# A change to a kernel

A Trainium2 kernel in Tile for eight cores. Each change is traced through the code before it is run; then its result is given, and at the end why.

## The inputs

From the reference program:

~~~python
D_MODEL = 1024
BATCH = 1
SEQ = 1024
DEPTH = 1
DEC_BATCH = 1
DEC_SEQ = 2048
PAST_LEN = 128
D_MIX = 2 * D_MODEL
D_FOURIER = D_MIX // 4
N_FGROUPS = 8
F_GROUP = D_FOURIER // N_FGROUPS
D_SSM = D_MIX - D_FOURIER
HEAD_DIM = 64
N_HEADS = D_SSM // HEAD_DIM
N_BC_GROUPS = 4
HEADS_PER_GROUP = N_HEADS // N_BC_GROUPS
D_STATE = 128
D_CONV = 5
CONV_PAD = D_CONV // 2
CONV_DIM = D_SSM + 2 * N_BC_GROUPS * D_STATE
CHUNK = 128
D_PLE = 256
D_IN_PROJ = 2 * D_FOURIER + D_SSM + CONV_DIM + 2 * N_HEADS
EPS = 1e-6
kernel_name = 'hybrid_fnet_ssd_bidir_encoder'
_drawn_inputs = setup_float32
def setup_float32(seed: int = 0) -> dict:
    key = jax.random.key(0)
    ks = jax.random.split(key, 20)
    nrm = jax.random.normal
    return {
        'x_prompt': nrm(ks[0], (BATCH, SEQ, D_MODEL), jnp.float32),
        'x_sample': nrm(ks[1], (DEC_BATCH, DEC_SEQ, D_MODEL), jnp.float32),
        'p_prompt': nrm(ks[2], (DEPTH, BATCH, SEQ, D_PLE), jnp.float32),
        'p_sample': nrm(ks[3], (DEPTH, DEC_BATCH, DEC_SEQ, D_PLE), jnp.float32),
        'norm_w': 1.0 + 0.02 * nrm(ks[4], (DEPTH, D_MODEL), jnp.float32),
        'w_in': nrm(ks[5], (DEPTH, D_MODEL, D_IN_PROJ), jnp.float32) * D_MODEL ** -0.5,
        'w_fmix': nrm(ks[6], (DEPTH, N_FGROUPS, F_GROUP, F_GROUP), jnp.float32) * F_GROUP ** -0.5,
        'conv_w': nrm(ks[7], (DEPTH, D_CONV, CONV_DIM), jnp.float32) * D_CONV ** -0.5,
        'conv_b': 0.02 * nrm(ks[8], (DEPTH, CONV_DIM), jnp.float32),
        'a_log_f': jnp.log(jax.random.uniform(ks[9], (DEPTH, N_HEADS), jnp.float32, 1.0, 16.0)),
        'a_log_b': jnp.log(jax.random.uniform(ks[10], (DEPTH, N_HEADS), jnp.float32, 1.0, 16.0)),
        'dt_bias_f': _dt_bias(ks[11]),
        'dt_bias_b': _dt_bias(ks[12]),
        'd_skip': 1.0 + 0.1 * nrm(ks[13], (DEPTH, N_HEADS), jnp.float32),
        'ssd_norm_w': 1.0 + 0.02 * nrm(ks[14], (DEPTH, D_SSM), jnp.float32),
        'w_out': nrm(ks[15], (DEPTH, D_MIX, D_MODEL), jnp.float32) * D_MIX ** -0.5,
        'w_ple_in': nrm(ks[16], (DEPTH, D_PLE, D_MODEL), jnp.float32) * D_PLE ** -0.5,
        'w_ple_gate': nrm(ks[17], (DEPTH, D_MODEL, D_MODEL), jnp.float32) * D_MODEL ** -0.5,
        'final_norm_w': 1.0 + 0.02 * nrm(ks[18], (D_MODEL,), jnp.float32),
    }
def setup_float32(seed=0):
    import zlib
    import numpy as np
    out = dict(_drawn_inputs(seed))
    spreads = {}
    factors = {'norm_w': 3.143,
     'conv_b': 9.105,
     'ssd_norm_w': 16.015,
     'final_norm_w': 8.399,
     'd_skip': 8.0}
    for name, (base, spread) in spreads.items():
        noise = np.random.default_rng([zlib.crc32(name.encode()), seed]).standard_normal(out[name].shape)
        drawn = base * np.exp(spread * noise) if base else spread * noise
        out[name] = __import__('jax').numpy.asarray(drawn.astype(out[name].dtype))
    for name, factor in factors.items():
        out[name] = (out[name] * factor).astype(out[name].dtype)
    return out
def setup_inputs():
    return {k: jnp.asarray(v).astype(jnp.bfloat16) for k, v in setup_float32(0).items()}
~~~

## The kernel

This version passes the check below. Parts that the changes do not touch are left out, as marked.

~~~python
import numpy as np
import ml_dtypes
import concourse.bass as bass
import concourse.tile as tile
from concourse import mybir
BF = mybir.dt.bfloat16
F32 = mybir.dt.float32
ACTF = mybir.ActivationFunctionType
ALU = mybir.AluOpType
PSUM = bass.MemoryType.PSUM
EPS = 1e-6
ALLC = [list(range(8))]
def input_shard_spec():
    return {}
def _consts(nc):
# ... lines 16 to 19 left out
    masks = nc.inline_tensor(m.astype(bf), name="c_masks")
# ... lines 21 to 33 left out
    return masks, dft, dftp, chan
def kernel(tc, ins, outs):
    nc = tc.nc
    V, S, G, T = nc.vector, nc.scalar, nc.gpsimd, nc.tensor
# ... lines 38 to 42 left out
    es = ExitStack()
    with es:
        const = es.enter_context(tc.sbuf_pool(name="const", bufs=1))
        ov = es.enter_context(tc.sbuf_pool(name="ov", bufs=1))
        work = es.enter_context(tc.sbuf_pool(name="work", bufs=2))
        psA = es.enter_context(tc.psum_pool(name="psA", bufs=2))
        psB = es.enter_context(tc.psum_pool(name="psB", bufs=2))
        psC = es.enter_context(tc.psum_pool(name="psC", bufs=2))
        psD = es.enter_context(tc.psum_pool(name="psD", bufs=2))
        KB = 1024
        W = ov.tile([128, 8, 774], BF, name="W", offset=56 * KB)
        win = ins["w_in"]
        xTs = {}
        def load_xT(o, b):
            xT = ov.tile([128, 8, 512], BF, name="xT", bufs=2, offset=69 * KB)
            nc.sync.dma_start_transpose(out=xT[:], in_=o.x[0, b * 512:(b + 1) * 512, :])
            xTs[o.q, b] = xT
        xtoks = {}
        def load_xtok(o, b, eng=None):
            for i in range(4):
                xt = xtoks[o.q, b, i] = const.tile([128, 1024], BF, name="xtok", bufs=4)
                (eng or nc.sync).dma_start(out=xt[:], in_=o.x[0, b * 512 + i * 128:b * 512 + (i + 1) * 128, :])
        def wseg(eng, o, n, src):
            eng.dma_start(out=W[:, :, o:o + n],
                          in_=win[0, :, bass.ds(src, n)].rearrange("(k p) n -> p k n", p=128))
        class Q:
            pass
        qs = []
        for q, (xn, pn, N, si) in enumerate(seqs):
            o = Q()
            o.x, o.p, o.N, o.nch, o.nb, o.q = ins[xn], ins[pn], N, N // 128, N // 512, q
            qs.append(o)
        P, M = qs
        normw = const.tile([128, 8], BF, name="normw")
        normwf = const.tile([128, 8], F32, name="normwf")
        masks = const.tile([128, 6, 128], BF, name="masks")
        U, LO, SUF, PRE, ID, ONE = [masks[:, i, :] for i in range(6)]
        nh = const.tile([128, 4], F32, name="nh")
        def wscale(lo, hi):
            for k in range(8):
                V.tensor_scalar(W[:, k, lo:hi], W[:, k, lo:hi], normwf[:, k:k + 1], None, ALU.mult)
        def load_start():
            load_xT(M, 0)
            nc.scalar.dma_start(out=normw[:], in_=ins["norm_w"][0, :].rearrange("(k p) -> p k", p=128),
                                allow_slow_non_contiguous=True)
            load_xtok(M, 0, nc.scalar)
            wseg(nc.scalar, 0, 128, 2560 + 192 * pid)
            nc.scalar.dma_start(out=masks[:], in_=c_masks[:])
            wseg(nc.sync, 128, 64, 2560 + 128 + 192 * pid)
            wseg(nc.sync, 192, 64, 512 + 64 * pid)
            wseg(nc.sync, 256, 128, 4096 + 128 * grp)
            wseg(nc.sync, 384, 128, 4608 + 128 * grp)
            wseg(nc.sync, 512, 192, 1024 + 192 * pid)
            wseg(nc.sync, 704, 64, 64 * pid)
            wseg(nc.sync, 768, 3, 5120 + 3 * pid)
            wseg(nc.sync, 771, 3, 5144 + 3 * pid)
            V.tensor_copy(normwf[:], normw[:])
            G.memset(nh[:], -0.5)
            wscale(0, 128)
            wscale(128, 256)
            wscale(256, 384)
            wscale(384, 512)
            wscale(512, 774)
        dtb = Aneg = dsk = cwT = cbr = diag = Gm = None
        def setup2():
            nonlocal dtb, Aneg, dsk, cwT, cbr, diag
            cwr = const.tile([5, 448], BF, name="cwr")
            cw = ins["conv_w"]
            cb = ins["conv_b"]
            csegs = [(0, 192, 192 * pid), (192, 128, 1536 + 128 * grp), (320, 128, 2048 + 128 * grp)]
            cbr = const.tile([1, 448], BF, name="cbr")
            for o, n, src in csegs:
                G.dma_start(out=cwr[:, o:o + n], in_=cw[0, :, bass.ds(src, n)])
                G.dma_start(out=cbr[:, o:o + n], in_=cb[0:1, bass.ds(src, n)])
            cwT = const.tile([128, 4, 6], F32, name="cwT")
            diag = const.tile([128, 4, 5, 128], BF, name="diag")
            for i, (o, n) in enumerate([(0, 128), (128, 64), (192, 128), (320, 128)]):
                pt = psB.tile([128, 2, 8], BF, tag="b", name="pt_cw")
                T.transpose(pt[0:n, 0, 0:5], cwr[:, o:o + n], masks[0:5, 4, 0:5])
                T.transpose(pt[0:n, 1, 0:1], cbr[:, o:o + n], masks[0:1, 4, 0:1])
# ... lines 123 to 129 stand in the diff
                            in_=ins[nm][0:1, bass.ds(3 * pid, 3)].partition_broadcast(128))
            dtb = const.tile([128, 6], F32, name="dtb")
            V.tensor_copy(dtb[:], hv[:, 0:6])
            Aneg = const.tile([128, 6], F32, name="Aneg")
            S.activation(Aneg[:], hv[:, 6:12], ACTF.Exp)
            V.tensor_scalar(Aneg[:], Aneg[:], -1.0, None, ALU.mult)
            dsk = const.tile([128, 3], F32, name="dsk")
            V.tensor_copy(dsk[:], hv[:, 12:15])
        def setup3():
            nonlocal Gm
            wf = const.tile([64, 64], BF, name="wf")
            G.dma_start(out=wf[:], in_=ins["w_fmix"][0, bass.ds(pid, 1), :, :].rearrange("o c d -> (o c) d"))
            chan = const.tile([64, 128], BF, name="chan")
            G.dma_start(out=chan[:], in_=c_chan[:])
            pg = psB.tile([128, 128], F32, tag="b", name="pg")
            T.matmul(pg[64:128, 0:64], chan[:, 0:64], wf[:], start=True, stop=True)
            T.matmul(pg[64:128, 64:128], chan[:, 64:128], wf[:], start=True, stop=True)
            Gm = const.tile([128, 2, 4, 256], BF, name="Gm")
            lay = [[(0, 1), (0, 1), (1, 1), (1, 1)], [(0, 1), (1, 1), (1, 1), (0, -1)],
                   [(0, 1), (0, -1), (1, 1), (1, -1)], [(0, 1), (1, -1), (1, 1), (0, 1)]]
            for q, N in enumerate((1024, 2048)):
                for c in range(4):
                    for i, (w, sg) in enumerate(lay[c]):
                        S.mul(Gm[64:128, q, c, 64 * i:64 * i + 64], pg[64:128, 64 * w:64 * w + 64],
                                        float(sg) / float(np.sqrt(N)))
        dft = ov.tile([128, 4, 4, 2, 512], BF, name="dft", offset=0)
        dftp = const.tile([128, 4, 2, 2, 256], BF, name="dftp")
        wple = const.tile([128, 2, 1024], BF, name="wple")
        ssw = const.tile([128, 16], BF, name="ssw")
        fnw = const.tile([128, 1024], BF, name="fnw")
        L = {}
        def load_dft():
            for c in range(4):
                nc.sync.dma_start(out=dft[:, c], in_=c_dft[:, c])
            nc.sync.dma_start(out=dftp[:], in_=c_dftp[:])
        def load_small():
            G.memset(ssw[:], 1.0)
            snv = ins["ssd_norm_w"][0, :].rearrange("(r f) -> f r", f=192)
            sswv = ssw[:].rearrange("p (r two) -> p r two", two=2)
            nc.sync.dma_start(out=sswv[:, :, 0], in_=snv[0:128, :], allow_slow_non_contiguous=True)
            nc.sync.dma_start(out=sswv[0:64, :, 1], in_=snv[128:192, :], allow_slow_non_contiguous=True)
            nc.sync.dma_start(out=wple[:], in_=ins["w_ple_in"][0].rearrange("(k p) n -> p k n", p=128))
            nc.sync.dma_start(out=fnw[:], in_=ins["final_norm_w"][:].unsqueeze(0).partition_broadcast(128))
        def load_wout():
            wout = L["wout"] = ov.tile([128, 16, 1024], BF, name="wout", offset=0)
            wo = ins["w_out"]
            for r in range(8):
                b = 512 + 192 * r
                nc.sync.dma_start(out=wout[:, 2 * r, :], in_=wo[0, b:b + 128, :])
                nc.sync.dma_start(out=wout[0:64, 2 * r + 1, :], in_=wo[0, b + 128:b + 192, :])
                nc.sync.dma_start(out=wout[64:128, 2 * r + 1, :], in_=wo[0, 64 * r:64 * r + 64, :])
        def load_wgate():
            wgate = L["wgate"] = ov.tile([128, 8, 1024], BF, name="wgate", offset=32 * KB)
            nc.sync.dma_start(out=wgate[:], in_=ins["w_ple_gate"][0].rearrange("(k p) n -> p k n", p=128))
        for o in qs:
            q, N = o.q, o.N
            off = 32 * KB
            def big(shape, dt, name, nbytes):
                nonlocal off
                if q == 0:
                    return const.tile(shape, dt, name=name)
                t = ov.tile(shape, dt, name=name, offset=off)
                off += nbytes
                return t
            o.C = big([128, N], BF, f"C{q}", 2 * N)
            o.u = big([128, N + 4], BF, f"u{q}", 2 * N + 64)
            o.sz = big([128, o.nch, 256], BF, f"sz{q}", 512 * o.nch)
            o.Sb = big([128, o.nch, 192], BF, f"Sb{q}", 384 * o.nch)
            V.memset(o.u[:, 0:2], 0.0)
            V.memset(o.u[:, N + 2:N + 4], 0.0)
            o.dt = const.tile([128, o.nch, 6], F32, name=f"dt{q}")
            o.a = const.tile([128, o.nch, 6], BF, name=f"a{q}")
            o.ey = const.tile([128, o.nch, 6], F32, name=f"ey{q}")
            o.dec = const.tile([128, o.nch, 6], F32, name=f"dec{q}")
# ... lines 204 to 232 stand in the diff
                S.copy(dst, src)
            pend.clear()
        def in_proj(o, b):
            rstd, rrow = o.rs[b]
            xT = xTs[o.q, b]
            pr = o.pr[b] = const.tile([128, 3, 516], BF, name="projr", bufs=3)
            if b == 0:
                V.memset(pr[:, :, 0:2], 0.0)
            else:
                G.tensor_copy(pr[:, :, 0:2], o.pr[b - 1][:, :, 512:514])
            if b == o.nb - 1:
                V.memset(pr[:, :, 514:516], 0.0)
            for t in range(4):
                pp = psA.tile([128, 512], F32, tag="a", name="pp")
                for k in range(8):
# ... lines 248 to 255 stand in the diff
                for k in range(8):
                    T.matmul(pp[:], xT[:, k, i * 128:(i + 1) * 128], W[:, k, 512:774], start=(k == 0), stop=(k == 7))
# ... lines 258 to 267 stand in the diff
                pc = psB.tile([128, 512], F32, tag="b", name="pc")
                for k in range(5):
                    T.matmul(pc[:], diag[:, 2 + t, k, :], pr[:, 1 + t, k:k + 512],
                             start=(k == 0), stop=(k == 4))
                if t == 0:
                    o.B[b] = work.tile([128, 512], BF, name="Bc")
                    dst = o.B[b][:]
# ... lines 275 to 280 stand in the diff
                pc = psB.tile([128, 192], F32, tag="b", name="pcx")
                T.matmul(pc[:], masks[0:1, 5, :], cbr[:, 0:192], start=True, stop=False, skip_group_check=True)
                for k in range(5):
                    T.matmul(pc[:, 0:128], pr[:, 0, i * 128 + k:i * 128 + k + 128], diag[:, 0, k, :],
                             start=False, stop=(k == 4), skip_group_check=True)
                for k in range(5):
# ... lines 287 to 293 stand in the diff
                hs = slice(3 * d, 3 * d + 3)
                T.matmul(pd[:, 0, :, hs], m_in, o.a[:, cs, hs], start=True, stop=True, skip_group_check=True)
                T.matmul(pd[:, 1, :, hs], m_ex, o.a[:, cs, hs], start=True, stop=True, skip_group_check=True)
            T.matmul(pd[:, 2], ONE, o.a[:, cs, :], start=True, stop=True, skip_group_check=True)
            S.activation(o.ey[:, cs, :], pd[:, 0], ACTF.Exp)
            S.activation(o.dec[:, cs, :], pd[:, 2], ACTF.Exp)
            wgt = work.tile([128, 4, 2, 6], BF, name="wgt")
            S.activation(wgt[:, :, 1, :], pd[:, 1], ACTF.Exp)
            V.tensor_tensor(wgt[:, :, 1, :], wgt[:, :, 1, :], o.dt[:, cs, :], ALU.mult)
            V.tensor_copy(wgt[:, :, 0, :], o.dt[:, cs, :])
            pb = psB.tile([128, 4, 128], BF, tag="b", name="pb")
            for i in range(4):
                c = b * 4 + i
                T.transpose(pb[:, i, :], o.B[b][:, i * 128:(i + 1) * 128], ID)
            Bt = work.tile([128, 4, 128], BF, name="Bt")
            S.copy(Bt[:], pb[:])
            pcb = psC.tile([128, 4, 128], F32, tag="c", name="pcb")
            for i in range(4):
                c = b * 4 + i
                T.matmul(pcb[:, i, :], o.B[b][:, i * 128:(i + 1) * 128], o.C[:, c * 128:(c + 1) * 128],
                         start=True, stop=True)
            cbm = work.tile([128, 4, 2, 128], BF, name="cbm")
            V.tensor_tensor(cbm[:], pcb[:].unsqueeze(2).to_broadcast([128, 4, 2, 128]),
                            masks[:, 0:2, :].unsqueeze(1).to_broadcast([128, 4, 2, 128]), ALU.mult)
# ... lines 318 to 333 stand in the diff
                V.tensor_tensor(GG[:], E[:].unsqueeze(1).to_broadcast([128, 2, 3, 128]),
                                cbm[:, i].unsqueeze(2).to_broadcast([128, 2, 3, 128]), ALU.mult)
                XX = work.tile([128, 2, 6, 64], BF, name="XX")
                xsv = o.xs[b][:, i, :].rearrange("p (h d) -> p h d", h=3)
                V.tensor_tensor(XX[:].rearrange("p v (d h) e -> p (v d) h e", d=2),
                                xsv.unsqueeze(1).to_broadcast([128, 4, 3, 64]),
                                wgt[:, i].rearrange("p v (d h) -> p (v d) h", d=2).unsqueeze(3).to_broadcast([128, 4, 3, 64]),
# ... lines 341 to 349 stand in the diff
                    for d in range(2):
                        T.matmul(py[:, 64 * h:64 * h + 64], GG[:, d, h, :], XX[:, 0, 3 * d + h, :],
                                 start=False, stop=(d == 1), skip_group_check=True)
                yd = o.ysend[:, c, 0:192]
                if c == 0:
# ... lines 355 to 362 stand in the diff
                if c < o.nch - 1:
                    for h in range(3):
                        hs = slice(64 * h, 64 * h + 64)
                        V.scalar_tensor_tensor(o.hf[:, hs], o.hf[:, hs], o.dec[:, c, h:h + 1], pS[:, hs],
                                               ALU.mult, ALU.add)
                    o.Hf = work.tile([128, 192], BF, name="Hf")
# ... lines 369 to 385 stand in the diff
            for c in range(4):
                for kh in range(nkt // 2):
                    pz = psB.tile([128, 2, 256], F32, tag="b", name="pz")
                    for kt in range(2):
                        s0 = 2 + c + 512 * (2 * kh + kt)
                        T.matmul(pz[:, kt], o.u[64:128, s0:s0 + 509:4], Gm[64:128, o.q, c, :], start=True, stop=True)
                    if (c + kh) % 2:
                        S.copy(Z[:, c, 2 * kh:2 * kh + 2, :], pz[:])
                    else:
                        V.tensor_copy(Z[:, c, 2 * kh:2 * kh + 2, :], pz[:])
        def fourierK(o):
            nkt = o.N // 512
            Z = o.Z
            tab = dft if nkt == 4 else dftp
            for j in range(nkt):
                pf = psB.tile([128, 256], F32, tag="b", name="pf")
                for half in range(2):
                    lst = [(c, kt, s) for c in ((0, 2), (1, 3))[half] for kt in range(nkt) for s in range(2)]
                    for n, (c, kt, s) in enumerate(lst):
                        k0 = 128 * j
                        T.matmul(pf[:, 128 * half:128 * half + 128],
                                 tab[:, c, kt, s, k0:k0 + 128],
                                 Z[:, c, kt, 128 * s:128 * s + 128],
# ... lines 409 to 418 stand in the diff
            if c == o.nch - 1:
                V.tensor_copy(o.hb[:], o.Sb[:, c, :])
            else:
                for h in range(3):
                    hs = slice(64 * h, 64 * h + 64)
                    V.scalar_tensor_tensor(o.hb[:, hs], o.hb[:, hs], o.dec[:, c, 3 + h:4 + h], o.Sb[:, c, hs],
# ... lines 425 to 430 stand in the diff
                hstep(o, hi - 1)
                hstep(o, hi - 2)
            for c in range(hi - 1, lo - 1, -1):
                ys = o.ysend[:, c, 0:192]
                hstep(o, c - 2)
                if c < o.nch - 1:
                    po = psD.tile([128, 3, 64], F32, tag="d", name="po")
                    T.matmul(po[:].rearrange("p h d -> p (h d)"), o.C[:, c * 128:(c + 1) * 128],
                             o.Hb.pop(c)[:], start=True, stop=True)
                    t = work.tile([128, 3, 64], BF, name="tb")
# ... lines 441 to 446 stand in the diff
                S.activation(sqs[:], o.ysend[:, c, 0:192], ACTF.Square,
                             accum_out=o.ysend[:, c, 256:258].bitcast(F32))
        def a2a(o, half, rnd):
            if rnd == 1:
                Y = work.tile([128, 8, 258], BF, name="Y", bufs=1)
            else:
                Y = ov.tile([128, 8, 258], BF, name="YA", offset=64 * KB)
            with tc.collective(replica_groups=ALLC, shared_outs=[Y[:]], sems=1) as cc:
                (recv,) = cc.sems
                inc = cc.remote_dma_broadcast_einops(Y[:].bitcast(mybir.dt.int32), o.ysend[:, 8 * half:8 * half + 8, :].bitcast(mybir.dt.int32), remote_sem=recv,
                                                     rearrange="R p S f -> S p R f")
                cc.wait_inc(recv, 16, acquire=[Y[:]])
            return Y
        def body(late, o, half, Y):
            wout, wgate = L["wout"], L["wgate"]
            xr = ov.tile([128, 1024], BF, name="xr", offset=83 * KB)
            row = (8 * half + pid) * 128
            nc.sync.dma_start(out=xr[:], in_=o.x[0, bass.ds(row, 128), :])
            pr = late.tile([128, 256], BF, name="pr", bufs=1)
            nc.sync.dma_start(out=pr[:], in_=o.p[0, 0, bass.ds(row, 128), :])
            sv = Y[:, :, 256:258].bitcast(F32).rearrange("p (g t) o -> p g (t o)", t=2)
            gs = late.tile([128, 4], F32, name="gs")
            V.tensor_tensor(gs[:], sv[:, :, 0], sv[:, :, 1], ALU.add)
            V.tensor_scalar(gs[:], gs[:], 1.0 / 384, EPS, ALU.mult, ALU.add)
# ... lines 471 to 476 stand in the diff
                for i in range(4):
                    kk = q4 * 4 + i
# ... lines 479 to 484 stand in the diff
                T.transpose(pt[:, i, :], pr[:, 128 * i:128 * i + 128], ID)
            S.copy(pT[:], pt[:])
            h = ov.tile([128, 1024], F32, name="h", offset=73 * KB)
            hb = ov.tile([128, 1024], BF, name="hbf", tag="hbf", offset=79 * KB)
            for n in range(2):
                ns = slice(512 * n, 512 * n + 512)
                ph = psA.tile([128, 512], F32, tag="a", name="ph")
                for k in range(16):
# ... lines 493 to 498 stand in the diff
                for i in range(4):
# ... lines 500 to 505 stand in the diff
                pg2 = psA.tile([128, 512], F32, tag="a", name="pg2")
                for k in range(8):
                    T.matmul(pg2[:], hT[:, k, :], wgate[:, k, ns], start=(k == 0), stop=(k == 7))
                gt = ov.tile([128, 512], F32, name="gt", offset=81 * KB)
                S.activation(gt[:], pg2[:], ACTF.Tanh, scale=0.5)
                pl = psC.tile([128, 512], F32, tag="c", name="pl")
                for k in range(2):
                    T.matmul(pl[:], pT[:, k, :], wple[:, k, ns], start=(k == 0), stop=(k == 1))
# ... lines 514 to 526 stand in the diff
                (recv,) = cc.sems
                cc.remote_dma_broadcast_einops(og_t[:], om[:], remote_sem=recv, repeat="R p f -> S p R f")
# ... lines 529 to 591 stand in the diff
~~~

## The check

Each version is built for the chip and then run in the instruction-level simulator with its race detector on. The run must end, and the outputs must be finite and agree with the reference within bounds. A version can fail by a data race, a semaphore race, a deadlock, NaN or inf, wrong values, a read of memory that it has not written, or a refusal by the build. The simulator fills memory that was never written with NaN and refuses most reads of bytes that still belong to an earlier tile. Tile gives a tile its slot at its first write; tiles of one tag take their slots in the order in which the code first writes them, while other ready work may be reordered; a deadlock over slots is found when the kernel is built.

## Change 1, to the kernel above

~~~diff
--- before.py
+++ after.py
@@ -123,7 +123,7 @@
                 V.tensor_copy(cwT[0:n, i, 0:5], pt[0:n, 0, 0:5])
                 V.tensor_copy(cwT[0:n, i, 5:6], pt[0:n, 1, 0:1])
                 for k in range(5):
-                    G.tensor_scalar(diag[0:n, i, k, 0:n], masks[0:n, 4, 0:n], cwT[0:n, i, k:k + 1], None, ALU.mult)
+                    V.tensor_scalar(diag[0:n, i, k, 0:n], masks[0:n, 4, 0:n], cwT[0:n, i, k:k + 1], None, ALU.mult)
             hv = const.tile([128, 15], BF, name="hv")
             for i, nm in enumerate(["dt_bias_f", "dt_bias_b", "a_log_f", "a_log_b", "d_skip"]):
                 G.dma_start(out=hv[:, 3 * i:3 * i + 3],
@@ -204,29 +204,34 @@
             o.hf = const.tile([128, 192], F32, name=f"hf{q}")
             o.hb = const.tile([128, 192], F32, name=f"hb{q}")
             o.ysend = const.tile([128, o.nch, 258], BF, name=f"ys{q}")
-            o.B, o.xs, o.pr, o.rs = {}, {}, {}, {}
+            o.B, o.xs, o.pr, o.rs, o.R = {}, {}, {}, {}, {}
         def sq1(o, b, i):
             if i == 0:
                 o.rs[b] = work.tile([128, 4], F32, name="ss", bufs=3)
             xt = xtoks.pop((o.q, b, i))
             S.activation(xt[:], xt[:], ACTF.Square, accum_out=o.rs[b][:, i:i + 1])
-        def rfin(o, b):
+        def rfin_a(o, b):
             ss = o.rs[b]
             rstd = work.tile([128, 4], F32, name="rstd", bufs=4)
             V.tensor_scalar(rstd[:], ss[:], 1.0 / 1024, EPS, ALU.mult, ALU.add)
             G.tensor_tensor(rstd[:], rstd[:], nh[:, 0:4], ALU.pow)
+            rb = work.tile([128, 4, 128], BF, name="rb", bufs=1)
+            for i in range(4):
+                V.tensor_scalar(rb[:, i, :], ONE, rstd[:, i:i + 1], None, ALU.mult)
+            o.rs[b] = (rstd, rb)
+        def rfin_b(o, b):
+            rstd, rb = o.rs[b]
             rp = psC.tile([128, 512], F32, tag="c", name="rp")
             for i in range(4):
-                rb = work.tile([128, 128], BF, name="rb")
-                V.tensor_scalar(rb[:], ONE, rstd[:, i:i + 1], None, ALU.mult)
-                T.matmul(rp[:, i * 128:(i + 1) * 128], rb[:], ID, start=True, stop=True)
-            rrow = const.tile([128, 512], F32, name="rrow", bufs=3)
+                T.matmul(rp[:, i * 128:(i + 1) * 128], rb[:, i, :], ID, start=True, stop=True)
+            rrow = const.tile([128, 512], F32, name="rrow", bufs=2)
             S.copy(rrow[:], rp[:])
             o.rs[b] = (rstd, rrow)
         def stats(o, b):
             for i in range(4):
                 sq1(o, b, i)
-            rfin(o, b)
+            rfin_a(o, b)
+            rfin_b(o, b)
         pend = []
         def flush():
             for dst, src in pend:
@@ -248,8 +253,9 @@
                     T.matmul(pp[:], W[:, k, t * 128:(t + 1) * 128], xT[:, k, :], start=(k == 0), stop=(k == 7))
                 dst = o.u[:, 2 + b * 512:2 + (b + 1) * 512] if t == 1 else pr[:, max(0, t - 1), 2:514]
                 V.tensor_tensor(dst, pp[:], rrow[:], ALU.mult)
-            if b > 0:
-                G.tensor_copy(o.pr[b - 1][:, :, 514:516], pr[:, :, 2:4])
+                if t == 3 and b > 0:
+                    G.tensor_copy(o.pr[b - 1][:, :, 514:516], pr[:, :, 2:4])
+                yield 1
             for i in range(4):
                 c = b * 4 + i
                 pp = psA.tile([128, 262], F32, tag="a", name="ppt")
@@ -258,10 +264,12 @@
                 S.activation(o.sz[:, c, :], pp[:, 0:256], ACTF.Silu, scale=rstd[:, i:i + 1])
                 flush()
                 V.scalar_tensor_tensor(o.dt[:, c, :], pp[:, 256:262], rstd[:, i:i + 1], dtb[:], ALU.mult, ALU.add)
+                yield 1
             cs = slice(b * 4, b * 4 + 4)
             S.activation(o.dt[:, cs, :], o.dt[:, cs, :], ACTF.Softplus)
             V.tensor_tensor(o.a[:, cs, :], o.dt[:, cs, :],
                             Aneg[:].unsqueeze(1).to_broadcast([128, 4, 6]), ALU.mult)
+            yield 1
         def conv(o, b):
             pr = o.pr[b]
             for t in range(2):
@@ -275,6 +283,7 @@
                 else:
                     dst = o.C[:, b * 512:(b + 1) * 512]
                 S.activation(dst, pc[:], ACTF.Silu, bias=cwT[:, 2 + t, 5:6])
+                yield 1
             o.xs[b] = work.tile([128, 4, 192], BF, name="xs")
             for i in range(4):
                 c = b * 4 + i
@@ -287,7 +296,13 @@
                     T.matmul(pc[:, 128:192], o.u[0:64, c * 128 + k:c * 128 + k + 128], diag[0:64, 1, k, 0:64],
                              start=False, stop=(k == 4), skip_group_check=True)
                 S.activation(o.xs[b][:, i, :], pc[:], ACTF.Silu)
-        def intra(o, b, nxt=None):
+                yield 1
+        def mkR(o, c):
+            R = o.R[c] = work.tile([128, 2, 3, 128], BF, name="R", bufs=3)
+            for d, m in enumerate((U, LO)):
+                G.tensor_tensor(R[:, d], m.unsqueeze(1).to_broadcast([128, 3, 128]),
+                                o.a[:, c, 3 * d:3 * d + 3].unsqueeze(2).to_broadcast([128, 3, 128]), ALU.mult)
+        def intra(o, b, nxt=None, fill=None):
             cs = slice(b * 4, b * 4 + 4)
             pd = psC.tile([128, 3, 4, 6], F32, tag="c", name="pd")
             for d, (m_in, m_ex) in enumerate([(U, SUF), (LO, PRE)]):
@@ -318,16 +333,13 @@
             Es = {}
             def expo(i):
                 c = b * 4 + i
-                R = work.tile([128, 2, 3, 128], BF, name="R")
-                for d, m in enumerate((U, LO)):
-                    G.tensor_tensor(R[:, d], m.unsqueeze(1).to_broadcast([128, 3, 128]),
-                                    o.a[:, c, 3 * d:3 * d + 3].unsqueeze(2).to_broadcast([128, 3, 128]), ALU.mult)
+                R = o.R.pop(c)
                 pse = psC.tile([128, 3, 128], F32, tag="c", name="pse")
                 T.matmul(pse[:], SUF, R[:, 0], start=True, stop=False)
                 T.matmul(pse[:], PRE, R[:, 1], start=False, stop=True)
                 E = Es[i] = work.tile([128, 3, 128], BF, name="E", bufs=3)
                 S.activation(E[:], pse[:], ACTF.Exp)
-            def chunk(i):
+            def chunk_a(i):
                 c = b * 4 + i
                 E = Es[i]
                 GG = work.tile([128, 2, 3, 128], BF, name="GG")
@@ -341,9 +353,15 @@
                                 ALU.mult)
                 xsD = work.tile([128, 3, 64], BF, name="xsD")
                 G.tensor_tensor(xsD[:], xsv, dsk[:].unsqueeze(2).to_broadcast([128, 3, 64]), ALU.mult)
+                return GG, XX, xsD
+            def chunk_b(i, GG, XX, xsD):
+                c = b * 4 + i
                 pS = psD.tile([128, 384], F32, tag="d", name="pS")
                 T.matmul(pS[:], Bt[:, i, :], XX[:, 1].rearrange("p h d -> p (h d)"), start=True, stop=True)
                 pend.append((o.Sb[:, c, :], pS[:, 192:384]))
+                if c > 0:
+                    po = psC.tile([128, 3, 64], F32, tag="c", name="pof")
+                    T.matmul(po[:].rearrange("p h d -> p (h d)"), o.C[:, c * 128:(c + 1) * 128], o.Hf[:], start=True, stop=True)
                 py = psD.tile([128, 192], F32, tag="d", name="py")
                 T.matmul(py[:], ID, xsD[:].rearrange("p h d -> p (h d)"), start=True, stop=False, skip_group_check=True)
                 for h in range(3):
@@ -355,8 +373,6 @@
                     V.memset(o.hf[:], 0.0)
                     S.copy(yd, py[:])
                 else:
-                    po = psC.tile([128, 3, 64], F32, tag="c", name="pof")
-                    T.matmul(po[:].rearrange("p h d -> p (h d)"), o.C[:, c * 128:(c + 1) * 128], o.Hf[:], start=True, stop=True)
                     t = work.tile([128, 3, 64], BF, name="tf")
                     V.tensor_tensor(t[:], po[:], o.ey[:, c, 0:3].unsqueeze(2).to_broadcast([128, 3, 64]), ALU.mult)
                     V.tensor_tensor(yd, py[:], t[:].rearrange("p h d -> p (h d)"), ALU.add)
@@ -369,17 +385,22 @@
                     V.tensor_copy(o.Hf[:], o.hf[:])
             expo(0)
             for i in range(4):
+                if b * 4 + i + 2 < o.nch:
+                    mkR(o, b * 4 + i + 2)
                 if i < 3:
                     expo(i + 1)
                     flush()
-                chunk(i)
-                if nxt and i == 0:
-                    sq1(*nxt, 0)
-                    sq1(*nxt, 1)
-                if nxt and i in (1, 2):
-                    sq1(*nxt, i + 1)
-                if nxt and i == 2:
-                    rfin(*nxt)
+                t3 = chunk_a(i)
+                if fill:
+                    fill(i)
+                chunk_b(i, *t3)
+                if nxt and i < 2:
+                    sq1(*nxt, 2 * i)
+                    sq1(*nxt, 2 * i + 1)
+                if nxt and i == 1:
+                    rfin_a(*nxt)
+            if nxt:
+                rfin_b(*nxt)
         def fourierZ(o):
             nkt = o.N // 512
             Z = o.Z = const.tile([128, 4, nkt, 256], BF, name="Z", tag="Z")
@@ -409,10 +430,11 @@
                                  start=(n == 0), stop=(n == len(lst) - 1), skip_group_check=True)
                 ri = work.tile([128, 128], F32, name="ri")
                 S.copy(ri[:], pf[:, 128:256])
-                yy = work.tile([128, 4, 64], F32, name="yy")
+                yy = work.tile([128, 4, 64], F32, name="yy", bufs=1)
                 V.tensor_tensor(yy[:, 0:2].rearrange("p a b -> p (a b)"), pf[:, 0:128], ri[:], ALU.add)
                 V.tensor_tensor(yy[:, 2:4].rearrange("p a b -> p (a b)"), pf[:, 0:128], ri[:], ALU.subtract)
                 V.tensor_tensor(o.ysend[:, j::nkt, 192:256], yy[:], o.sz[:, j::nkt, 192:256], ALU.mult)
+                yield 1
         def hstep(o, c):
             if c <= 0:
                 return
@@ -425,6 +447,10 @@
                                            ALU.mult, ALU.add)
             o.Hb[c - 1] = work.tile([128, 192], BF, name="Hb", bufs=4)
             G.tensor_copy(o.Hb[c - 1][:], o.hb[:])
+        def run(g, n=1000):
+            for _ in range(n):
+                if next(g, None) is None:
+                    break
         def outputs(o, hi, lo):
             if hi == o.nch:
                 o.Hb = {}
@@ -441,6 +467,7 @@
                     V.tensor_tensor(t[:], po[:], o.ey[:, c, 3:6].unsqueeze(2).to_broadcast([128, 3, 64]), ALU.mult)
                     V.tensor_tensor(ys, ys, t[:].rearrange("p h d -> p (h d)"), ALU.add)
                 G.tensor_tensor(ys, ys, o.sz[:, c, 0:192], ALU.mult)
+                yield 1
         def sumsq(o, half):
             for c in range(8 * half, 8 * half + 8):
                 sqs = work.tile([128, 192], BF, name="sqs")
@@ -471,6 +498,7 @@
             G.tensor_tensor(gs[:], gs[:], nh[:, 0:4], ALU.pow)
             for r in range(8):
                 V.tensor_scalar(Y[:, r, 0:192], Y[:, r, 0:192], gs[:, r // 2:r // 2 + 1], None, ALU.mult)
+            yield 1
             YT = ov.tile([128, 16, 128], BF, name="YT", offset=69 * KB)
             for q4 in range(4):
                 pt = psB.tile([128, 4, 128], BF, tag="b", name="ptY")
@@ -479,6 +507,8 @@
                     T.transpose(pt[:, i, :], Y[:, kk // 2, 128 * (kk % 2):128 * (kk % 2) + 128], ID)
                 V.tensor_tensor(YT[:, q4 * 4:q4 * 4 + 4, :], pt[:],
                                 ssw[:, q4 * 4:q4 * 4 + 4].unsqueeze(2).to_broadcast([128, 4, 128]), ALU.mult)
+                if q4 % 2:
+                    yield 1
             pT = late.tile([128, 2, 128], BF, name="pT", bufs=1)
             pt = psB.tile([128, 2, 128], BF, tag="b", name="ptP")
             for i in range(2):
@@ -493,6 +523,7 @@
                     T.matmul(ph[:], YT[:, k, :], wout[:, k, ns], start=(k == 0), stop=(k == 15))
                 V.tensor_tensor(h[:, ns], ph[:], xr[:, ns], ALU.add)
                 S.copy(hb[:, ns], h[:, ns])
+                yield 1
             hT = ov.tile([128, 8, 128], BF, name="hT", offset=77 * KB)
             for q4 in range(2):
                 pt = psB.tile([128, 4, 128], BF, tag="b", name="ptH")
@@ -500,6 +531,7 @@
                     kk = q4 * 4 + i
                     T.transpose(pt[:, i, :], hb[:, 128 * kk:128 * kk + 128], ID)
                 S.copy(hT[:, q4 * 4:q4 * 4 + 4, :], pt[:])
+            yield 1
             s2 = late.tile([128, 2], F32, name="s2")
             for n in range(2):
                 ns = slice(512 * n, 512 * n + 512)
@@ -514,13 +546,14 @@
                 V.scalar_tensor_tensor(gt[:], gt[:], 1.0, pl[:], ALU.add, ALU.mult)
                 V.scalar_tensor_tensor(h[:, ns], gt[:], 0.5, h[:, ns], ALU.mult, ALU.add)
                 S.activation(gt[:], h[:, ns], ACTF.Square, accum_out=s2[:, n:n + 1])
+                yield 1
             rs = late.tile([128, 1], F32, name="rs")
             V.tensor_tensor(rs[:], s2[:, 0:1], s2[:, 1:2], ALU.add)
             V.tensor_scalar(rs[:], rs[:], 1.0 / 1024, EPS, ALU.mult, ALU.add)
             G.tensor_tensor(rs[:], rs[:], nh[:, 0:1], ALU.pow)
             om = ov.tile([128, 1024], BF, name="hbf", tag="hbf", offset=79 * KB)
             V.scalar_tensor_tensor(om[:], h[:], rs[:, 0:1], fnw[:], ALU.mult, ALU.mult)
-            return om
+            bcast(o, half, om)
         def bcast(o, half, om):
             og_t = ov.tile([128, 8, 1024], BF, name="og", offset=48 * KB)
             with tc.collective(replica_groups=ALLC, shared_outs=[og_t[:]], sems=1) as cc:
@@ -529,63 +562,99 @@
                 cc.wait_inc(recv, 16, acquire=[og_t[:]])
             ovw = outs[o.q][0, 1024 * half:1024 * half + 1024, :].rearrange("(r p) f -> p r f", p=128)
             nc.sync.dma_start(out=ovw, in_=og_t[:])
+        def mix(*gens):
+            tot = max(n for _, n in gens)
+            done = [0] * len(gens)
+            for k in range(1, tot + 1):
+                for x, (g, n) in enumerate(gens):
+                    want = (k * n + tot - 1) // tot
+                    run(g, want - done[x])
+                    done[x] = want
+            for g, n in gens:
+                run(g)
         late = work
-        with tc.manual_schedule(engines={mybir.EngineType.Activation, mybir.EngineType.SP}):
+        with tc.manual_schedule(engines={mybir.EngineType.Activation, mybir.EngineType.SP, mybir.EngineType.PE,
+                                         mybir.EngineType.Pool}):
             load_start()
             stats(M, 0)
             load_xT(M, 1)
             load_xtok(M, 1)
+            ip = in_proj(M, 0)
+            run(ip, 4)
             setup2()
-            stats(M, 1)
-            in_proj(M, 0)
+            for i in range(4):
+                sq1(M, 1, i)
+            rfin_a(M, 1)
+            run(ip)
+            rfin_b(M, 1)
             load_xT(M, 2)
             load_xtok(M, 2)
-            stats(M, 2)
+            ip = in_proj(M, 1)
+            run(ip, 4)
+            for i in range(4):
+                sq1(M, 2, i)
+            rfin_a(M, 2)
             load_xtok(M, 3)
             load_dft()
-            in_proj(M, 1)
+            mkR(M, 0)
+            mkR(M, 1)
+            run(ip)
             load_xT(M, 3)
-            conv(M, 0)
-            intra(M, 0, (M, 3))
+            rfin_b(M, 2)
+            run(conv(M, 0))
+            ip = in_proj(M, 2)
+            intra(M, 0, (M, 3), lambda i: run(ip, 1))
             load_xtok(P, 0)
             load_small()
-            in_proj(M, 2)
+            run(ip)
             load_xT(P, 0)
-            conv(M, 1)
-            intra(M, 1, (P, 0))
+            run(conv(M, 1))
+            ip = in_proj(M, 3)
+            intra(M, 1, (P, 0), lambda i: run(ip, 1))
+            load_xtok(P, 1)
+            run(ip)
+            load_xT(P, 1)
             setup3()
-            load_xtok(P, 1)
-            in_proj(M, 3)
-            load_xT(P, 1)
-            conv(M, 2)
-            intra(M, 2, (P, 1))
-            in_proj(P, 0)
-            conv(M, 3)
+            run(conv(M, 2))
+            ip = in_proj(P, 0)
+            intra(M, 2, (P, 1), lambda i: run(ip, 1))
+            run(ip)
             fourierZ(M)
-            intra(M, 3)
-            fourierK(M)
+            run(conv(M, 3))
+            ip = in_proj(P, 1)
+            intra(M, 3, None, lambda i: run(ip, 1))
+            flush()
+            mkR(P, 0)
+            mkR(P, 1)
+            fk = fourierK(M)
+            mix((outputs(M, 16, 12), 4), (fk, 4))
             load_wout()
-            in_proj(P, 1)
-            outputs(M, 16, 8)
-            conv(P, 0)
+            mix((outputs(M, 12, 8), 4), (ip, 5))
+            mix((outputs(M, 8, 4), 4), (conv(P, 0), 6))
             sumsq(M, 1)
             Y0 = a2a(M, 1, 0)
-            outputs(M, 8, 0)
+            fourierZ(P)
+            mix((outputs(M, 4, 0), 4), (conv(P, 1), 6))
             load_wgate()
-            conv(P, 1)
-            fourierZ(P)
             sumsq(M, 0)
             Y1 = a2a(M, 0, 1)
-            intra(P, 0)
-            om = body(late, M, 1, Y0)
-            bcast(M, 1, om)
-            intra(P, 1)
+            g0 = body(late, M, 1, Y0)
+            intra(P, 0, None, lambda i: run(g0, 1 if i else 0))
+            run(g0, 2)
+            intra(P, 1, None, lambda i: run(g0, 1))
             flush()
-            fourierK(P)
-        outputs(P, 8, 0)
-        sumsq(P, 0)
-        om = body(late, M, 0, Y1)
-        bcast(M, 0, om)
-        Y2 = a2a(P, 0, 2)
-        om = body(late, P, 0, Y2)
-        bcast(P, 0, om)
+            run(g0)
+            g1 = body(late, M, 0, Y1)
+            fk = fourierK(P)
+            ob = outputs(P, 8, 0)
+            run(ob, 1)
+            run(fk, 1)
+            run(ob, 1)
+            run(fk)
+            for _ in range(6):
+                run(ob, 1)
+                run(g1, 1)
+            sumsq(P, 0)
+            Y2 = a2a(P, 0, 2)
+            run(g1)
+            run(body(late, P, 0, Y2))
~~~

### Trace

1. Hunks in order.
 - diag build moves from `G` to `V`.
 - `rfin` splits into `rfin_a` (`rb` one [128,4,128] tile, bufs=1) and `rfin_b` (psC `rp`, `rrow` bufs 3 to 2). `o.R` is added.
 - `in_proj` becomes a generator: a yield per `t`, one per `i`, one at the end.
 - `conv` yields 6 times.
 - `mkR` takes over building `R` (bufs=3); `expo` pops it.
 - `chunk` splits into `chunk_a` and `chunk_b`; the `pof` matmul (psC) moves ahead of `py` (psD).
 - The `intra` loop gains `mkR`, `fill` and a closing `rfin_b`; `sq1` calls move earlier.
 - `fourierK` (`yy` bufs=1), `outputs` and `body` become generators; `body` calls `bcast`.
 - `mix` and `run` are added; `manual_schedule` now also lists PE and Pool; the main sequence is rewritten.

2. The diag on `V`: `masks` is BF in SBUF, `cwT` is an F32 [P,1] scalar, `diag` is BF in SBUF. All start at partition 0. Legal for VectorE.

3. Space per partition: `rb` goes from 2×256 to 1024 B (+512), `rrow` from 3×2048 to 2×2048 (−2048), `R` from 2×1536 to 3×1536 (+1536), `yy` from 2×1024 to 1024 (−1024). The net is −1024 B, so there is no shortage from these.

4. Are `rb` and `rrow` safe with fewer slots? `rfin_a(M, 1)` follows `rfin_b(M, 0)`, whose `rp` matmuls read the earlier `rb`. `rfin_a(M, 2)` follows `rfin_b(M, 1)`. For `rrow`, the third allocation is `rfin_b(M, 2)`, after `run(ip)` finished block 0 and the four `t` trips of block 1. The fourth, at the end of `intra(M, 0, ...)`, follows the use of block 1's row. No cycle here.

5. Is every `R` built before its pop? `mkR(M, 0)` and `mkR(M, 1)` come first. In block 0, trip 0 makes 2, trip 1 makes 3, trip 2 makes 4, trip 3 makes 5. Chunks 4 and 5 need `o.a` of block 1, so is that written? `in_proj(M, 1)` issues only `run(ip, 4)` first, but `run(ip)` ends it before `intra(M, 0, ...)`. Block 1 likewise makes 8 and 9 after `in_proj(M, 2)` has ended. For the last block the test `b * 4 + i + 2 < o.nch` stops at chunk 15. Three slots hold at most c, c+1 and c+2: `mkR` for c+2 follows the `expo` of c, so the names and slots fit.

6. `ip = in_proj(M, 0)` with `run(ip, 4)` comes before `setup2()`. Does it read `dtb` or `Aneg` too early? The four trips are `t` = 0..3, which use only `W`, `xT`, `rrow`. `dtb` is read at the fifth trip, after `setup2`. Closed by `run(ip)` standing after `setup2()`.

7. The psC order in a chunk: `pse(i+1)`, then `pof(i)`, with two slots. `pse(i+1)` needs `pof(i-1)` or `pse(i)` gone. `pof(i-1)` is read by the `t` op on VectorE in the previous trip, and `pse(i)` by the Exp in the previous `expo`. Both readers precede in code order. `o.Hf` for `pof(i)` is written by the previous chunk's `V.tensor_copy(o.Hf[:], o.hf[:])`. Nothing closes a loop.

8. psD holds tag "d" in two slots, shared by `pS`, `py` and `po`. The readers of `pS` are the `hf` update on VectorE and a deferred ScalarE copy: `pend.append((o.Sb[:, c, :], pS[:, 192:384]))`. That copy is emitted only by `flush()`. Trips of `intra(M, 0, (M, 3), ...)`:
 - i=0: `expo(1)`, `flush()` empty, `pS0`, `py0`; pend = {pS0}.
 - i=1: `expo(2)`, `flush()` copies pS0; `pS1`, `py1`; pend = {pS1}.
 - i=2: `expo(3)`, `flush()` copies pS1; `pS2`, `py2`; pend = {pS2}.
 - i=3: `if i < 3:` is false, so there is no flush before `pS3` and `py3`.

9. Does `fill(3)` flush in its place? `fill` is `lambda i: run(ip, 1)` on a fresh `in_proj(M, 2)`. `run(g, 1)` calls `next` once. The first four yields stand in the `t` loop, so `fill(0)` to `fill(3)` run `t` = 0..3. `flush()` stands in the following `i` loop, after `S.activation(o.sz[:, c, :], pp[:, 0:256], ...)`. None of the four fills reaches it.

10. At i=3, then, pS2 still owes its copy. `py2` is released after VectorE forms `yd`, so `pS3` can take that slot. `py3` then finds both slots held, by pS2 and pS3, each awaiting a copy not yet emitted. (If slots rotated strictly, `pS3` itself would wait on pS2.) Either way PE has a matmul of chunk 3 that needs `S.copy` of pS2 to run.

11. Where does that copy stand on ScalarE? After the loop comes `if nxt: rfin_b(*nxt)`: four matmuls `T.matmul(rp[...], rb[:, i, :], ID, ...)`, then `S.copy(rrow[:], rp[:])`. Next, `run(ip)` issues the `ppt` matmuls and the Silu, and only then `flush()`. On ScalarE the order is `rrow` copy, Silu of `ppt`, copy of pS2. On PE it is `py3`, `rp`, `ppt`.

12. Can PE slip `rp` and `ppt` past `py3`? Before the change only Activation and SP were in `manual_schedule`, so PE work could be reordered around the blocked matmul. `rfin` also ran at i=2, ahead of chunk 3. Now `mybir.EngineType.PE` is listed, so PE keeps the written order. The Trainium skill's PSUM page also says matmuls start and complete in program order, so issued matmuls will not pass a blocked one on the chip. Cycle: `py3` waits for the pS2 slot; the slot waits for the pS2 copy; that copy waits behind the `rrow` copy on ScalarE; the `rrow` copy waits for `rp`; `rp` stands behind `py3` on PE.

13. Do the other blocks behave alike? `intra(M, 1, (P, 0), ...)` and `intra(M, 2, (P, 1), ...)` have the same shape. `intra(M, 3, None, ...)` has no `rfin_b` and is followed at once by `flush()`. ScalarE can therefore copy pS2 there with no PE work in between, and that one closes without a cycle.

14. Remaining places, briefly. `body` reads `L["wgate"]` at its first `next`, after `load_wgate()`. `bcast` is defined before any generator body runs. The six `conv` yields match the 6 passed to `mix`. In `mix`, the final `run(g)` finishes every generator.

15. Weighing: the slot cycle in `intra(M, 0, ...)` follows from fixed orders on two engines, whatever the timing, and is met in the first block. No earlier data, space or legality fault was found. The one assumption is that listing PE in `manual_schedule` holds its written order. The forecast is a deadlock over the psD slots, found when the kernel is built.

Verdict before the run: it deadlocks (chance of passing: 6 in 100).

### Result

The version deadlocked.

~~~text
concourse.bass_interp.DeadlockException: Deadlock detected!
Tile py_833 (needed by I-834, InstMatmult from kernel.py::366) is waiting for a slot of tag 'd' of pool 'psD' (bufs=2); all of that tag's slots are held by pS_789, pS_829.
Tile xT_917 (needed by I-918, InstDmaTransposeAnt from kernel.py::58) is waiting for a slot of tag 'offset=70656 bytes=8192 bufs=2 align_bytes=32' of pool 'ov' (bufs=2); all of that tag's slots are held by xT_424, xT_555.
If the tiles on a line above must be live at the same time, raise bufs= for their tag or give some of them another tag.
If tiles on the same bytes must be live at the same time, give one of them other bytes, for example with offset= or a larger ring window.
Core 0, ins I-835, InstMatmult from kernel.py::369 deadlocked waiting for instruction I-834, InstMatmult from kernel.py::366 to start in instruction I-835
Core 0, ins I-836, InstMatmult from kernel.py::369 deadlocked waiting for instruction I-835, InstMatmult from kernel.py::369 to start in instruction I-836
Core 0, ins I-836, InstMatmult from kernel.py::369 deadlocked waiting for instruction I-834, InstMatmult from kernel.py::366 to start in instruction I-836
Core 0, ins I-837, InstMatmult from kernel.py::369 deadlocked waiting for instruction I-836, InstMatmult from kernel.py::369 to start in instruction I-837
Core 0, ins I-839, InstMatmult from kernel.py::369 deadlocked waiting for instruction I-838, InstMatmult from kernels/tile_own_8
~~~

## Trying a fix

Steps 8 to 12 found it. py_833, needed by I-834, is chunk 3's `py`; pS_789 and pS_829 are its `pS2` and `pS3`. The later xT_917 line follows from the PE standstill. Missing is a `flush()` before chunk 3 in every block.

~~~diff
--- before.py
+++ after.py
@@ -390,5 +390,5 @@
                 if i < 3:
                     expo(i + 1)
-                    flush()
+                flush()
                 t3 = chunk_a(i)
                 if fill:
~~~

In every trip the previous chunk's `pS` copy now stands before the next `pS` and `py`, so two psD slots suffice. The last `pS` is flushed by the rest of `in_proj`, by the explicit `flush()`, or by trip 0 of `intra(P, 1)`. No tile or byte is added. Counts for `R`, `rrow`, `projr`, `Hb` and `xT` close in code order. The remaining risk is a later slot, race or value fault behind the deadlock. Chance of passing: 86 in 100.

The patched version passed the check.

The run confirms that a `flush()` in every trip lets the build finish and the outputs agree, though it was not run on a chip. The patch cures the fault and gives up no part of the change. It only puts chunk 2's queued copy ahead of ScalarE's later work. The same line also serves the later blocks, `intra(P, 0, None, ...)` included, which no run tested alone. The blocks `intra(M, 3, None, ...)` and `intra(P, 1, None, ...)` did not need it, because the explicit `flush()` follows each at once, with no ScalarE work in between that waits for later PE work.

## Why change 1 failed

The deciding rule comes from the code and the message: a slot is freed only after all its readers, a copy that is only queued in `pend` included, and two engines hold their written order.

In the earlier kernel the same `if i < 3:` was present, but PE was not listed in `manual_schedule`, so later matmuls could be ordered ahead of a blocked one, and `rfin` ran at `i == 2`, ahead of chunk 3.

On a chip. The build stops while the instructions are being ordered, so no program exists and nothing reaches a chip.

The trace in hindsight. Steps 8 to 12 decided it, and they hold. Step 12's assumption that listing PE holds its order is supported by the deadlock itself, since a free PE order could have run `rp` and `ppt` first. Step 10's alternative about strict rotation is settled: the waiter is `py`, so `pS` of chunk 3 did get a slot. Step 13's blocks `intra(M, 1, (P, 0), ...)` and `intra(M, 2, (P, 1), ...)` had no report of their own, because the first block already stopped. Step 13 leaves out `intra(P, 0, None, ...)`: it has no `rfin_b`, but `run(g0, 2)` puts ScalarE copies that need later PE work ahead of the next `flush()`, so the same wait was open there. The patched version flushes in each trip and so covers that block too.

To carry over. When a change puts more engines under a fixed order, find for each slot the last reader that frees it, a deferred one included. That reader may be emitted after the instruction that waits for the slot, but on its own engine it must not stand behind work that needs anything ordered after that waiting instruction. Check the last trip of a loop as well, with the code that follows it.
